# Two-layer trunk with stick-breaking, latent and retention branches and squared-ReLU MLP

A Trainium2 kernel in Tile, and a series of changes to it. Each change is traced through the code, then its result is given.

The kernel runs two layers, each with three token-mixing branches, gates, an output product and an MLP whose down products are partly done by a Strassen scheme. `Weights` streams weight chunks and blocks by DMA into raw buffers, splits each unit into a high and a low `float32r` part in four `his`/`los` pairs, and hands them to TensorE. Most activations live in tiles of 42 `slot` tags, taken and returned through `get` and `put`; the `work` and `aT` tags serve attention first and MLP weight blocks afterwards. Every tag of `sb` and `psum` has one slot, granted at a tile's first write once the previous tile of the tag has had its last access. Semaphores follow from the recorded reads and writes, and manual `NoSync` edges only shape the order of issue.

## The inputs

The reference program's inputs, by name, type and shape:

~~~text
x: float32 [1, 512, 1024]
positions: int32 [1, 512]
norm_mix_g: float32 [2, 1024]
w_in: float32 [2, 1024, 7328]
mla_q_norm_g: float32 [2, 384]
mla_w_uq: float32 [2, 384, 768]
mla_kv_norm_g: float32 [2, 256]
mla_w_ukv: float32 [2, 256, 1024]
ret_norm_g: float32 [2, 512]
w_branch: float32 [2, 3, 512, 1024]
w_out: float32 [2, 1024, 1024]
norm_mlp_g: float32 [2, 1024]
w_up: float32 [2, 1024, 4096]
w_down: float32 [2, 4096, 1024]
final_norm_g: float32 [1024]
~~~

## The kernel

This version passes the check below. Parts that the changes do not touch are left out, as marked.

~~~python
from collections import deque
from contextlib import ExitStack
import numpy as np
import concourse.bass as bass
import concourse.tile as tile
from concourse import mybir
from concourse._compat import with_exitstack
F32 = mybir.dt.float32
R = mybir.dt.float32r
I32 = mybir.dt.int32
AF = mybir.ActivationFunctionType
ALU = mybir.AluOpType
AX = mybir.AxisListType
P = 128
D = 1024
S = 512
DEPTH = 2
EPS = 1e-6
NT = S // P
KD = D // P
DFF = 4096
HEADS = 8
PAIRS = HEADS // 2
MASK = -1e30
GATE_RUN = (2, 2, 4)
SC = 96.0**-0.5
C_C, C_KPE, C_SBQ, C_SBK, C_SBV = 0, 640, 672, 1184, 1696
C_RQ, C_RK, C_RV, C_RG, C_GATE = 2208, 2720, 3232, 3744, 4256
K_ID, K_STRICT, K_CAUSAL = 0, 128, 256
K_DEC = 384
K_XI = K_DEC + HEADS * P
K_ZETA = K_XI + PAIRS * P
K_CD = K_ZETA + HEADS
K_FREQ = K_CD + PAIRS
K_END = K_FREQ + 32
G_MIX, G_MLP, G_CQ, G_CKV, G_RET, G_FIN, G_END = 0, 16, 32, 38, 42, 50, 58
class Weights:
    def __init__(self, nc, raws, his, los, ahead):
# ... lines 39 to 44 left out
        self.queues = {"c": deque(), "p": deque()}
        self.pools = {"c": deque(raws), "p": deque()}
        self.retired = []
        self.bufs = {}
        self.n_split = 0
        self.n_take = 0
# ... lines 51 to 54 left out
    def chunk(self, srcs, k, cols, units):
        c = len(self.chunks)
        self.chunks.append((srcs, k, cols))
        self.left.append(len(units))
        self.queues["c"].append(c)
        for u in units:
            self.units.append((c, u))
    def block(self, kind, srcs):
        c = len(self.chunks)
        self.chunks.append((srcs, 4, 512))
        self.left.append(None)
        self.queues[kind].append(c)
        return c
    def product(self, fn, last):
        self.units.append((None, (fn, last)))
    def raw(self, c):
        _, k, cols = self.chunks[c]
        return self.bufs[c][1][:, : k * cols].rearrange("p (k c) -> p k c", c=cols)
    def part(self, c, u):
        b = self.bufs[c][1]
        return b[u] if isinstance(b, tuple) else b[:, u * 1024 : (u + 1) * 1024]
    def load(self, kind):
        c = self.queues[kind].popleft()
        self.bufs[c] = (kind, self.pools[kind].popleft())
        if self.left[c] is not None:
            view = self.raw(c)
            for src, col in self.chunks[c][0]:
                self.nc.sync.dma_start(view[:, :, col : col + src.shape[2]], src)
            return
        srcs = self.chunks[c][0]
        if len(srcs) == 1:
            b = self.bufs[c][1]
            if isinstance(b, tuple):
                for u in range(2):
                    self.nc.sync.dma_start(self.wide(b[u]), srcs[0][:, 2 * u : 2 * u + 2])
            else:
                self.nc.sync.dma_start(b[:, :2048].rearrange("p (k c) -> p k c", c=512), srcs[0])
            return
        for n, src in enumerate(srcs):
            for u in range(2):
                self.late(
                    self.nc.gpsimd.dma_start(
                        self.wide(self.part(c, u)),
                        src[:, 2 * u : 2 * u + 2],
                        **({"accum_op": ALU.add} if n else {}),
                    )
                )
    @staticmethod
    def wide(a):
        return a.rearrange("p (k c) -> p k c", c=512)
    def first(self, engine):
        c = self.queues["c"].popleft()
        self.bufs[c] = ("c", self.pools["c"].popleft())
        view = self.raw(c)
        (src, _), k = self.chunks[c][0][0], self.chunks[c][1]
        self.nc.sync.dma_start(view[:, : k // 2], src[:, : k // 2])
        engine.dma_start(view[:, k // 2 :], src[:, k // 2 :])
    def feed(self):
        for kind in ("c", "p"):
            while self.queues[kind] and self.pools[kind]:
                self.load(kind)
    def release(self, c):
        kind, b = self.bufs.pop(c)
        if any(b is r for r in self.retired):
            return
        self.pools[kind].append(b)
        self.feed()
    def split(self):
        nc = self.nc
        u = self.n_split
        c, what = self.units[u]
        s = self.free.popleft()
        self.slot[u] = s
        self.n_split += 1
        if c is None:
            fn, last = what
            src = fn()
            hi, lo = self.his[s][:, :1024], self.los[s][:, :1024]
            nc.scalar.copy(hi, src)
            nc.vector.tensor_sub(lo, src, hi.bitcast(F32))
            self.views[u] = (self.wide(hi), self.wide(lo))
            if last is not None:
                self.release(last)
            return
        k0, k1, c0, c1, form = what
        src = self.raw(c)[:, k0:k1, c0:c1]
        nk, w = k1 - k0, c1 - c0
        if form is None:
            hi = self.his[s][:, : nk * w].rearrange("p (k c) -> p k c", c=w)
            lo = self.los[s][:, : nk * w].rearrange("p (k c) -> p k c", c=w)
            self.last = (nc.scalar.copy(hi, src).ins, nc.vector.tensor_sub(lo, src, hi.bitcast(F32)).ins)
        elif form == "kv":
            hi = self.his[s][:, : nk * w].rearrange("p (k c) -> p k c", c=w)
            lo = self.los[s][:, : nk * w].rearrange("p (k c) -> p k c", c=w)
            for k in range(nk):
# ... lines 150 to 152 left out
                nc.vector.tensor_sub(lo[:, k].rearrange("p (s h d) -> p h s d", s=2, d=64), a, b.bitcast(F32))
        else:
            w = 128
            hi = self.his[s][:, : nk * w].rearrange("p (k c) -> p k c", c=w)
            lo = self.los[s][:, : nk * w].rearrange("p (k c) -> p k c", c=w)
            if form == 0:
                parts = [(0, 0, 96), (96, 80, 16), (112, 64, 16)]
            else:
                parts = [(64, 0, 64), (0, 64, 32), (32, 80, 16), (48, 64, 16)]
            for dst, at, n in parts:
# ... lines 163 to 171 left out
    def pump(self):
        while self.free and self.n_split < min(len(self.units), self.n_take + self.ahead):
            self.split()
    def take(self, n=1):
        while self.n_split < self.n_take + n:
            self.split()
        got = list(range(self.n_take, self.n_take + n))
        self.n_take += n
        self.pump()
        return got, [self.views[u] for u in got]
    def done(self, got):
        for u in got:
            del self.views[u]
            self.free.append(self.slot.pop(u))
@with_exitstack
def trunk_kernel(
# ... lines 188 to 198 left out
    w_down: bass.AP,
    consts: bass.AP,
    out: bass.AP,
):
    nc = tc.nc
    sb = ctx.enter_context(tc.tile_pool(name="sb", bufs=1))
    psum = ctx.enter_context(tc.tile_pool(name="psum", bufs=1, space=bass.MemoryType.PSUM))
    dram = ctx.enter_context(tc.tile_pool(name="dram", bufs=1, space=bass.MemoryType.DRAM))
    def buf(name, shape, dt=F32):
        return sb.tile(shape, dt, name=name, tag=name)
    N_SLOTS = 42
    slots = deque(range(N_SLOTS))
    owner = {}
    def get(dtype=F32):
        i = slots.popleft()
        t = sb.tile([P, 512], dtype, name=f"slot{i}", tag=f"slot{i}")
        owner[id(t)] = (i, t)
        return t
    def get2():
        return get(R), get(R)
    def put(*ts):
        for t in ts:
            slots.append(owner.pop(id(t))[0])
    xh = [buf(f"xh{k}", [P, S], R) for k in range(KD)]
    xl = [buf(f"xl{k}", [P, S], R) for k in range(KD)]
    put(*(get() for _ in range(N_SLOTS)))
    extra = buf("extra", [P, 1024])
    work = deque()
    hold = {}
    def attention_buffers():
        work.extend(buf(f"work{i}", [P, 2, 512]) for i in range(3))
        hold["aT"] = buf("aT", [P, 5, 512])
    def mlp_buffers():
        work.clear()
        a = hold["wide"] = buf("aT", [P, 2048])
        w = [buf(f"work{i}", [P, 1024]) for i in range(3)] + [extra]
        W.pools["c"].append(a)
        pairs = [(w[0], w[1]), (w[2], w[3])]
        hold["pairs"] = pairs
        W.pools["p"].extend(pairs)
        W.feed()
    raws = [buf(f"raw{i}", [P, 2048]) for i in range(2)]
    his = [buf(f"whi{i}", [P, 1024], R) for i in range(4)]
    los = [buf(f"wlo{i}", [P, 1024], R) for i in range(4)]
    W = Weights(nc, raws, his, los, ahead=2)
    W.late = lambda i: tc.add_manual_dep(i.ins, pows[-1].name, order, reason="in the order of the program")
    zt = deque(psum.tile([P, 2, 512], F32, name=f"z{i}", tag=f"z{i}") for i in range(2))
    tt = deque(psum.tile([P, 512], F32, name=f"t{i}", tag=f"t{i}") for i in range(2))
    dt = deque(psum.tile([P, 512], F32, name=f"d{i}", tag=f"d{i}")[:, :] for i in range(2))
    spare = [z[:, e] for z in zt for e in range(2)]
    def rot(q):
        t = q.popleft()
        q.append(t)
        return t
    phase = {"set": None, "first": None, "all": []}
    order = mybir.DependencyInfo(mybir.DependencyClass.NoSync, mybir.DependencyReason.DATA)
    def use_set(name):
        if phase["set"] == name:
            return
        pre = nc.scalar.preload_act_table_set(name).ins
        for i in phase["all"]:
            tc.add_manual_dep(pre, i.name, order, reason="table set")
        phase.update(set=name, first=pre, all=[])
    def table(out, in_, func, **kw):
        i = nc.scalar.activation(out, in_, func, **kw).ins
        tc.add_manual_dep(i, phase["first"].name, order, reason="table set")
        phase["all"].append(i)
# ... lines 266 to 270 left out
    def defer(fn, delay=0):
        later.append((clock["t"] + delay, fn))
    def run_later():
        while later and later[0][0] <= clock["t"]:
            later.popleft()[1]()
    def flush():
        while later:
            later.popleft()[1]()
    def dense_psum():
        while not dt:
            later.popleft()[1]()
        return dt.popleft()
    def lend():
        if not lent:
            lent.append(True)
            dt.extend(spare)
    def reclaim():
        lent.clear()
        while not all(any(t is q for q in dt) for t in spare):
            later.popleft()[1]()
        own = [t for t in dt if not any(t is q for q in spare)]
        dt.clear()
        dt.extend(own)
    def evacuate(ps, fn):
        def go():
            fn()
            dt.append(ps)
        defer(go)
# ... lines 299 to 313 left out
    def finish():
        flush()
        while live:
            a = live[0]
            for y in a[0]:
                assert not isinstance(y, str) or y in ready, y
            live.popleft()
# ... lines 321 to 332 left out
    def planes(ap, k):
        return ap.rearrange("(k p) c -> p k c", p=P)
    def plan_T(ap, width=256):
        v = planes(ap, 0)
        nk, cols = v.shape[1], v.shape[2]
        for c in range(0, cols, width):
            w = min(width, cols - c)
            step = 1024 // nk
            W.chunk([(v[:, :, c : c + w], 0)], nk, w, [(0, nk, a, a + min(step, w - a), None) for a in range(0, w, step)])
    def plan_N(ap, width=256):
        v = planes(ap, 0)
        nk, cols = v.shape[1], v.shape[2]
        for c in range(0, cols, width):
            W.chunk([(v[:, :, c : c + width], 0)], nk, width, [(0, nk // 2, 0, width, None), (nk // 2, nk, 0, width, None)])
    def plan_wide(ap):
        v = planes(ap, 0)
        for k in range(0, KD, 4):
            W.chunk([(v[:, k : k + 4], 0)], 4, 512, [(0, 2, 0, 512, None), (2, 4, 0, 512, None)])
    def plan_strassen(ap):
# ... lines 352 to 357 left out
        b21 = W.block("c", [w21])
        def add(dst, a, b, u):
            d = W.part(dst, u)
            nc.vector.tensor_add(d, W.part(a, u), W.part(b, u))
            return d
        def plain(c, last=True):
            for u in range(2):
                W.product(lambda u=u: W.part(c, u), c if u and last else None)
# ... lines 366 to 374 left out
    def plan():
        for l in range(DEPTH):
            wi = w_in[l]
            plan_T(wi[:, C_SBQ : C_SBQ + 256], 128 if l == 0 else 256)
            plan_T(wi[:, C_SBK : C_SBK + 256])
            plan_N(wi[:, C_SBV : C_SBV + 256])
            v = planes(wi[:, C_SBV + 256 : C_SBV + 512], 0)
            kp = planes(wi[:, C_KPE : C_KPE + 32], 0)
            W.chunk([(v[:, 0:6], 0), (kp[:, 0:6], 256)], 6, 288, [(0, 3, 0, 288, None), (3, 6, 0, 288, None)])
            W.chunk([(v[:, 6:8], 0), (kp[:, 6:8], 256)], 2, 288, [(0, 2, 0, 288, None)])
            plan_T(wi[:, C_SBQ + 256 : C_SBQ + 512])
            plan_T(wi[:, C_SBK + 256 : C_SBK + 512])
            plan_T(wi[:, C_C : C_C + 640])
            plan_wide(wi[:, C_RV : C_RV + 512])
            plan_wide(wi[:, C_RG : C_RG + 512])
            uq = planes(mla_w_uq[l], 0)
            ukv = planes(mla_w_ukv[l], 0)
            def plan_uq(h0):
                W.chunk([(uq[:, :, h0 * 96 : h0 * 96 + 384], 0)], 3, 384, [(0, 3, 96 * e, 96 * e + 96, e % 2) for e in range(4)])
            def plan_ukv(i):
                W.chunk([(ukv[:, :, i * 512 : i * 512 + 512], 0)], 2, 512, [(0, 2, 0, 512, "kv")])
            plan_ukv(0)
            plan_uq(0)
            plan_ukv(1)
            plan_uq(4)
            def plan_gates(n):
                for m in range(0, KD, GATE_RUN[n]):
                    w = GATE_RUN[n] * P
                    plan_T(wi[:, C_GATE + n * D + m * P : C_GATE + n * D + m * P + w])
                    plan_T(w_branch[l, n][:, m * P : m * P + w])
            plan_gates(1)
            plan_wide(wi[:, C_RQ : C_RQ + 512])
            plan_wide(wi[:, C_RK : C_RK + 512])
            plan_gates(0)
            plan_gates(2)
            plan_T(w_out[l])
            for g in range(4):
                plan_T(w_up[l][:, g * D : g * D + D])
                if g < 3:
                    plan_strassen(w_down[l][g * D : g * D + D, :])
                    continue
                for _ in range(2 if l == DEPTH - 1 else 1):
                    plan_T(w_down[l][g * D : g * D + D, :])
    ident = buf("ident", [P, P])
    strict = buf("strict", [P, P])
    causal = buf("causal", [P, P])
    decay = buf("decay", [P, 2, PAIRS * P])
    xi = buf("xi", [P, PAIRS, P])
    zeta = buf("zeta", [P, HEADS])
    cdec = buf("cdec", [P, PAIRS])
    freq = buf("freq", [P, 32])
    gain = buf("gain", [P, G_END])
    rhalf = buf("rhalf", [P, DEPTH * 4])
    ones = buf("ones", [P, 1])
    mhalf = buf("mhalf", [P, HEADS])
    cos = buf("cos", [P, NT, 32])
    sin = buf("sin", [P, NT, 32])
    base = buf("base", [P, NT, 64])
    rcos = buf("rcos", [P, NT, 32])
    rsin = buf("rsin", [P, NT, 32])
    rstd_b = buf("rstd_b", [P, S])
    rkv_b = buf("rkv_b", [P, S])
    small = deque(buf(f"small{i}", [P, HEADS]) for i in range(10))
    posf = buf("posf", [P, NT])
    kpe = buf("kpe", [P, NT, 32])
    kna = buf("kna", [P, NT, 32])
    x_dram = [xT.rearrange("(k p) t -> k p t", p=P)]
    x_dram += [dram.tile([KD, P, S], F32, name=f"x_dram{l}", tag=f"x_dram{l}") for l in range(1, DEPTH)]
    pows = []
    def tiny():
        return rot(small)
    def to_rstd(ms, n, width, power=-0.5):
        a = tiny()
        nc.vector.tensor_scalar(a[:, :width], ms, 1.0 / n, EPS, op0=ALU.mult, op1=ALU.add)
        r = tiny()
        pows.append(nc.gpsimd.tensor_tensor(r[:, :width], a[:, :width], mhalf[:, :width], op=ALU.pow).ins)
        return r
    def token_sums(parts, n=NT):
        ps = rot(tt)
        for t in range(n):
            for i, a in enumerate(parts):
                nc.tensor.matmul(
                    ps[:, t : t + 1], a[:, t * P : (t + 1) * P], ones, start=(i == 0), stop=(i == len(parts) - 1)
                )
        return ps[:, :n]
    def row_sums(ps, sq):
        nc.tensor.matmul(ps, ones.to_broadcast([P, P]), sq, start=True, stop=True)
    def spread_to(ps, r, n=NT):
        for t in range(n):
            nc.tensor.matmul(
                ps[:, t * P : (t + 1) * P], r[:, t : t + 1].to_broadcast([P, P]), ident, start=True, stop=True
            )
    def spread(r, dst):
        ps = rot(tt)
        spread_to(ps, r)
        nc.vector.tensor_copy(dst, ps)
    def split_to(hi, lo, src, g=None):
        if g is None:
            nc.scalar.copy(hi, src)
            nc.vector.tensor_sub(lo, src, hi.bitcast(F32))
        else:
            nc.scalar.activation(hi, src, AF.Copy, scale=g)
            nc.vector.scalar_tensor_tensor(lo, in0=src, scalar=g, in1=hi.bitcast(F32), op0=ALU.mult, op1=ALU.subtract)
    def mm_T(ps, wh, wl, xs):
        n = len(xs)
        for k in range(n):
            h, o = xs[k]
            w = h.shape[-1]
            nc.tensor.matmul(ps[:, :w], wh[k], h, start=(k == 0), stop=False)
# ... lines 484 to 486 left out
    def mm_N(ps, wh, wl, xs, t):
        n = len(xs)
        N = ps.shape[-1]
        tok = slice(t * P, (t + 1) * P)
        for k in range(n):
            h, o = xs[k][0][:, tok], xs[k][1][:, tok]
            nc.tensor.matmul(ps, h, wh[k], start=(k == 0), stop=False)
            nc.tensor.matmul(ps, h, wl[k], start=False, stop=False)
            nc.tensor.matmul(ps, o, wh[k], start=False, stop=(k == n - 1))
            if k % 2 == 1 or k == n - 1:
                yield (2 if k % 2 == 1 else 1) * 3 * N * 0.425
    X = [(xh[k], xl[k]) for k in range(KD)]
    class Later:
        def __init__(self, parts, n, cols=slice(0, S)):
            self.parts, self.n, self.cols = parts, n, cols
        def __len__(self):
            return self.n
        def __getitem__(self, k):
            while not isinstance(self.parts.get(k), tuple):
                later.popleft()[1]()
            return tuple(a[:, self.cols] for a in self.parts[k])
    def tile_T(xs, evac):
        got, [(hi, lo)] = W.take()
        ps = dense_psum()
        nk = len(xs)
        yield from mm_T(ps, [hi[:, k] for k in range(nk)], [lo[:, k] for k in range(nk)], xs)
        W.done(got)
        evacuate(ps, lambda: evac(ps))
    def tiles_N(n_units, evac):
# ... lines 516 to 518 left out
        N = wh[0].shape[-1]
# ... lines 520 to 560 left out
    def get_A(e, j):
        aT = hold["aT"]
        if e == 0:
            return aT[:, j, j * P :]
        return aT[:, 4 - j, : 512 - j * P]
    def mask(z, i, m):
        d = z[:, :, i * P : (i + 1) * P]
        nc.vector.tensor_add(d, d, m.unsqueeze(1).to_broadcast([P, 2, P]))
    def transposed_A(i, a):
        for e in range(2):
            ps = rot(tt)
            for m in range(i + 1):
                j = m if e == 0 else i - m
                nc.tensor.transpose(ps[:, m * P : (m + 1) * P], a[:, e, j * P : (j + 1) * P], ident)
            put_A(i, e, ps)
    def weighted(p, v, put_y):
# ... lines 577 to 588 left out
        put_y(ps)
    def pairs_pipeline(first, second, last, need):
        units = [(p, i) for p in range(PAIRS) for i in range(NT)]
        n = len(units) + 2
# ... lines 593 to 606 left out
    def stick_breaking(qT, kT, v, yb):
        def first(p, i):
            z = rot(zt)
            N = (i + 1) * P
            M = max(N, 256)
            tok = slice(i * P, (i + 1) * P)
            for e in range(2):
                nc.tensor.matmul(z[:, e, :M], qT[p][e][:, tok], kT[p][e][:, :M], start=True, stop=False)
                nc.tensor.matmul(z[:, e, :M], qT[p][2 + e][:, tok], kT[p][e][:, :M], start=False, stop=True)
            mask(z, i, strict)
            a = work.popleft()
            rest = []
            for e in range(2):
                rest.append(get())
                table(rest[e][:, :N], z[:, e, :N], AF.Sigmoid, scale=-1.0)
            table(a[:, :, :N], z[:, :, :N], AF.Sigmoid)
            for e in range(2):
                u = rest[e][:, :N][:, ::-1]
                nc.vector.tensor_tensor_scan(u, u, ones.to_broadcast([P, N]), 1.0, ALU.mult, ALU.mult)
                nc.vector.tensor_mul(a[:, e, : N - 1], a[:, e, : N - 1], rest[e][:, 1:N])
            put(*rest)
            return a
        def last(p):
            put(*qT.pop(p), *kT.pop(p))
            yb[p] = get()
            weighted(p, v, lambda ps: nc.scalar.copy(yb[p], ps))
            if p == PAIRS - 1:
                put(*v)
        def need(p):
            return f"sb{p}"
        yield from pairs_pipeline(first, transposed_A, last, need)
    def latent(qT, kT, v, ya):
        def first(p, i):
            z = rot(zt)
            N = (i + 1) * P
            for e in range(2):
                h = 2 * p + e
                nc.tensor.matmul(z[:, e, :N], qT[h][:, i * P : (i + 1) * P], kT[h][:, :N], start=True, stop=True)
            mask(z, i, causal)
            a = work.popleft()
            m = tiny()
            nc.vector.tensor_reduce(m[:, 0:2], z[:, :, :N], axis=AX.X, op=ALU.max, negate=True)
            s = tiny()
            for e in range(2):
                table(a[:, e, :N], z[:, e, :N], AF.Exp, bias=m[:, e : e + 1], accum_out=s[:, e : e + 1])
            r = tiny()
            nc.vector.reciprocal(r[:, 0:2], s[:, 0:2])
            for e in range(2):
                nc.vector.tensor_scalar_mul(a[:, e, :N], a[:, e, :N], r[:, e : e + 1])
            return a
# ... lines 657 to 663 left out
        def need(p):
            return f"mla{p}"
        yield from pairs_pipeline(first, transposed_A, last, need)
    def retention(l, rq, rk, rv, rg, yc):
        temps = deque(hold["aT"][:, r] for r in range(5))
        st = [{} for _ in range(NT)]
        def tget():
            return temps.popleft() if temps else get()
        def tput(*ts):
            for t in ts:
                if id(t) in owner:
                    put(t)
                else:
                    temps.append(t)
# ... lines 678 to 750 left out
        def norms(t):
# ... lines 752 to 763 left out
            var = tiny()
            nc.vector.tensor_reduce(var, q.rearrange("p (h d) -> p h d", h=HEADS), axis=AX.X, op=ALU.add)
            r = to_rstd(var, 64, HEADS)
            table(q, rg[t], AF.Tanh, scale=0.5)
            nc.vector.scalar_tensor_tensor(q, in0=q, scalar=1.0, in1=rg[t], op0=ALU.add, op1=ALU.mult)
            put(rg[t])
            dv = d.rearrange("p (h d) -> p h d", h=HEADS)
            nc.vector.tensor_mul(dv, dv, r.unsqueeze(2).to_broadcast([P, HEADS, 64]))
            nc.vector.tensor_mul(d, d, q)
            tput(q)
        def store(t):
            d = st[t]["d"]
            ps = rot(tt)
            for p in range(PAIRS):
                nc.tensor.transpose(ps[:, p * P : (p + 1) * P], d[:, p * P : (p + 1) * P], ident)
            for p in range(PAIRS):
                split_to(
                    yc[p][0][:, t * P : (t + 1) * P],
# ... lines 782 to 788 left out
        for t in range(NT):
            steps.append((scores, t))
            if t + 1 < NT:
                steps.append((transposes, t + 1))
            if t:
                steps.append((store, t - 1))
            steps.append((outputs, t))
            steps.append((norms, t))
        steps.append((store, NT - 1))
        states = [get(), get()]
        for state in states:
            nc.gpsimd.memset(state, 0.0)
        transposes(0)
        for i, (step, t) in enumerate(steps):
            yield (i + 1) / len(steps)
            step(t)
        put(*states)
    def setup():
        plan()
        xs = [get() for _ in range(KD)]
        nc.scalar.dma_start(gain, gains)
        nc.sync.dma_start(xs[0], x_dram[0][0])
        W.first(nc.scalar)
        for k in range(1, KD):
            nc.sync.dma_start(xs[k], x_dram[0][k])
        W.feed()
        posi = buf("posi", [P, NT], I32)
        nc.gpsimd.dma_start(posi, positions)
        nc.gpsimd.dma_start(ident, consts[:, K_ID : K_ID + P])
        nc.gpsimd.dma_start(freq, consts[:, K_FREQ : K_FREQ + 32])
        nc.vector.memset(ones, 1.0)
        nc.vector.memset(mhalf, -0.5)
        for k in range(KD):
            split_to(xh[k], xl[k], xs[k], gain[:, G_MIX + k : G_MIX + k + 1])
        nc.scalar.activation(rhalf, gain[:, G_RET : G_RET + 8], AF.Copy, scale=0.5)
        def constants():
            made = [
                nc.gpsimd.dma_start(strict, consts[:, K_STRICT : K_STRICT + P]),
                nc.gpsimd.dma_start(causal, consts[:, K_CAUSAL : K_CAUSAL + P]),
                nc.gpsimd.dma_start(decay.rearrange("p e c -> p (e c)"), consts[:, K_DEC : K_DEC + 1024]),
                nc.gpsimd.dma_start(xi.rearrange("p a c -> p (a c)"), consts[:, K_XI : K_XI + 512]),
                nc.gpsimd.dma_start(zeta, consts[:, K_ZETA : K_ZETA + HEADS]),
                nc.gpsimd.dma_start(cdec, consts[:, K_CD : K_CD + PAIRS]),
            ]
            for i in made:
                tc.add_manual_dep(i.ins, box["pow"].name, order, reason="behind the first loads")
        box = {}
        def stat_first():
            for k in range(KD):
                i = nc.scalar.activation(xs[k], xs[k], AF.Square).ins
                tc.add_manual_dep(i, W.last[0].name, order, reason="after the first products' operands")
                if k:
                    nc.vector.tensor_add(xs[0], xs[0], xs[k])
            box["next"] = to_rstd(token_sums([xs[0]]), D, NT)
            put(*xs)
            box["pow"] = pows[-1]
            constants()
        def tables():
            use_set("trig_and_small")
            a = get()
            i = nc.vector.tensor_copy(posf, posi).ins
            tc.add_manual_dep(i, W.last[1].name, order, reason="after the first products' operands")
            ang, n, r = a[:, 0:128], a[:, 128:256], a[:, 256:384]
            nc.vector.tensor_mul(
                ang.rearrange("p (t f) -> p t f", t=NT),
                posf.unsqueeze(2).to_broadcast([P, NT, 32]),
                freq.unsqueeze(1).to_broadcast([P, NT, 32]),
            )
            magic = 12582912.0
            nc.vector.tensor_scalar(n, ang, float(np.float32(1 / (2 * np.pi))), magic, op0=ALU.mult, op1=ALU.add)
            nc.vector.tensor_scalar_sub(n, n, magic)
            rest = 2 * np.pi
            parts = []
            for bits in (5, 13, 21):
                c = np.floor(rest * 2.0**bits) / 2.0**bits
                parts.append(float(c))
                rest -= c
            parts.append(float(np.float32(rest)))
            src = ang
            for c in parts:
                nc.vector.scalar_tensor_tensor(r, in0=n, scalar=-c, in1=src, op0=ALU.mult, op1=ALU.add)
                src = r
            lim = 3.1415925
            nc.vector.tensor_scalar(r, r, -lim, lim, op0=ALU.max, op1=ALU.min)
            table(sin.rearrange("p t f -> p (t f)"), r, AF.Sin)
            nc.scalar.activation(r, r, AF.Abs)
            nc.vector.tensor_scalar(r, r, -1.0, float(np.float32(np.pi / 2)), op0=ALU.mult, op1=ALU.add)
            table(cos.rearrange("p t f -> p (t f)"), r, AF.Sin)
            for i, (src, f) in enumerate(((cos, SC), (cos, SC), (sin, -SC), (sin, SC))):
                nc.vector.tensor_scalar_mul(base[:, :, 16 * i : 16 * i + 16], src[:, :, ::2], f)
            put(a)
        defer(stat_first, 9000)
        box["tables"] = tables
        return box
    def layer(l, box):
        held = {}
        def token_scale():
            r = box.pop("next")
            keep = held["rstd"] = buf(f"rstd_{l}", [P, NT])
            nc.vector.tensor_copy(keep, r[:, :NT])
            spread(keep, rstd_b)
        def rope_scale():
            if l == 0:
                box.pop("tables")()
            use_set("sigmoid_and_others")
            for dst, src in ((rcos, cos), (rsin, sin)):
                nc.vector.tensor_mul(dst, src, held["rstd"].unsqueeze(2).to_broadcast([P, NT, 32]))
# ... lines 896 to 921 left out
        def scaled_copy(dst, ps, t):
            nc.scalar.activation(dst, ps, AF.Copy, scale=held["rstd"][:, t : t + 1])
# ... lines 924 to 930 left out
        def put_v2(ps, t):
            scaled_copy(sv[t][:, 256:512], ps[:, 0:256], t)
            scaled_copy(kpe[:, t], ps[:, 256:288], t)
# ... lines 934 to 955 left out
            def go():
                ps = rot(tt)
                for t in range(NT):
                    nc.tensor.transpose(ps[:, t * P : (t + 1) * P], tmp[:, t * P : (t + 1) * P], ident)
                nc.scalar.copy(krot, ps)
                put(tmp)
# ... lines 962 to 1025 left out
        CQ = [cs[i] for i in range(3)]
        CKV = [cs[i] for i in (3, 4)]
        def put_mq(h):
            def go(ps):
                mq[h] = get()
                nc.vector.tensor_mul(mq[h], ps, tabs[h % 2])
                if h % 2:
                    ready.add(f"mla{h // 2}")
# ... lines 1034 to 1037 left out
                def go(ps):
                    for h, r in ((2 * p, slice(0, 64)), (2 * p + 1, slice(64, 128))):
                        o = slice(64, 128) if h % 2 == 0 else slice(0, 64)
                        mk[h] = get()
                        nc.vector.tensor_mul(mk[h][r], ps[r], rkv_b[r])
                        nc.scalar.copy(mk[h][o], krot[o])
# ... lines 1044 to 1074 left out
        def free_c(which):
            for i in which:
                for a in cs.pop(i):
                    put(a)
# ... lines 1079 to 1082 left out
        merged = {}
        def gates(n, ys, first, last):
            zs = []
            for m in range(0, KD, GATE_RUN[n]):
                def put_gate(ps):
                    z = get()
                    nc.vector.tensor_mul(z, ps, rstd_b)
                    table(z, z, AF.Tanh, scale=0.5)
                    zs.append(z)
# ... lines 1092 to 1119 left out
        def free_y(ys):
            for hi, lo in ys.values():
                put(hi, lo)
        def split_yb():
            for p in range(PAIRS):
                y = yb[p]
                yb[p] = get2()
                split_to(*yb[p], y)
                put(y)
# ... lines 1129 to 1133 left out
        def put_rot(dst):
            def go(ps, t):
                A, B = get(), get()
# ... lines 1137 to 1146 left out
        for dst in (rq, rk):
            yield from tiles_wide(put_rot(dst))
        defer(lambda: ready.add("ret"))
        yield ("finish",)
        yc = {p: get2() for p in range(PAIRS)}
        yield ("start", retention(l, rq, rk, rv, rg, yc), 44000)
        yield from gates(0, ya, False, False)
        yield ("finish",)
        ready.discard("ret")
        for p in range(PAIRS):
            ready.discard(f"sb{p}")
            ready.discard(f"mla{p}")
# ... lines 1159 to 1162 left out
        def reload():
            for k in range(KD):
                xm[k] = get()
                nc.gpsimd.dma_start(xm[k], x_dram[l][k])
        yield from gates(2, yc, False, True)
        defer(lambda: free_y(yc))
        defer(reload)
        stats = {}
        def new_x(m, g):
            q = get()
            nc.scalar.activation(q, xm[m], AF.Square)
            split_to(xh[m], xl[m], xm[m], gain[:, g + m : g + m + 1])
            if "s" not in stats:
                stats["s"] = q
            else:
                nc.vector.tensor_add(stats["s"], stats["s"], q)
                put(q)
        def put_out(m):
            def go(ps):
                nc.vector.tensor_add(xm[m], xm[m], ps)
                new_x(m, G_MLP + l * KD)
            return go
        M = Later(merged, KD)
        for m in range(KD):
            yield from tile_T(M, put_out(m))
        def free_M():
            for hi, lo in merged.values():
                put(hi, lo)
        defer(free_M)
        rstd2_b = rkv_b
        scale = {}
        def stat_mlp():
            keep = scale["+"] = buf(f"rmlp_{l}", [P, NT])
            nc.vector.tensor_scalar(keep, token_sums([stats["s"]]), 1.0 / D, EPS, op0=ALU.mult, op1=ALU.add)
            put(stats.pop("s"))
            nc.vector.reciprocal(keep, keep)
            minus = scale["-"] = buf(f"nmlp_{l}", [P, NT])
            nc.vector.tensor_scalar_mul(minus, keep, -1.0)
            spread(keep, rstd2_b)
        defer(stat_mlp, 3500)
        hid = {}
        def put_up(m):
            def go(ps):
                hi, lo = get2()
                h = get()
                nc.scalar.activation(h, ps, AF.Relu)
                nc.vector.tensor_mul(h, h, h)
                split_to(hi, lo, h)
                put(h)
                hid[m] = (hi, lo)
            return go
        def put_down(m, final):
            def go(ps):
                t = get()
                nc.vector.tensor_mul(t, ps, rstd2_b)
                nc.vector.tensor_add(xm[m], xm[m], t)
                put(t)
                if final:
                    new_x(m, G_MIX + (l + 1) * KD)
                    nc.gpsimd.dma_start(x_dram[l + 1][m], xm[m])
                    put(xm.pop(m))
            return go
        def put_last(m, c):
            def go(ps):
# ... lines 1227 to 1231 left out
                nc.scalar.activation(v, v, AF.Copy, scale=gain[:, G_FIN + m : G_FIN + m + 1])
                if m == KD - 1:
                    stats["t"] = q
                elif "s" not in stats:
                    stats["s"] = q
                else:
                    nc.vector.tensor_add(stats["s"][:, :256], stats["s"][:, :256], q[:, :256])
                    put(q)
            return go
        def output(c):
            s, t = stats.pop("s"), stats.pop("t")
            r = to_rstd(token_sums([s, t], 2), D, 2)
            ps = rot(tt)
            spread_to(ps, r, 2)
            for m in range(KD):
                nc.vector.tensor_mul(xm[m][:, c], xm[m][:, c], ps[:, :256])
                nc.sync.dma_start(out[m * P : (m + 1) * P, c], xm[m][:, c])
            put(s, t)
        acc = {}
        def strassen():
# ... lines 1252 to 1273 left out
            def block(t, i):
                return [H[t, i, q] for q in range(2)]
            def ready_early():
                split_part("P1", block(0, 0), False)
                s = [get() for _ in range(2)]
                for q in range(2):
                    nc.vector.tensor_sub(s[q], H[0, 0, q], H[1, 0, q])
                split_part("P7", s)
# ... lines 1282 to 1296 left out
            def take_banks(name):
                banks[name] = [dense_psum() for _ in range(2)]
# ... lines 1299 to 1333 left out
            def give(bank):
                def go():
                    dt.extend(banks.pop(bank))
                return go
            for m in range(KD):
                yield from tile_T(X, put_h(m))
                if m == 3:
# ... lines 1341 to 1346 left out
            defer(add_to("D", 1, 1, "-"))
            defer(lambda: split_part("P4", block(1, 1)))
            need("P6", parts)
            yield from product("P6", "B", False, False)
            defer(add_to("B", 1, 0, "+"))
            defer(lambda: split_part("P5", block(1, 0)))
            need("P4", parts)
            yield from product("P4", "D", False, True)
            defer(add_to("D", 1, 0, "+"))
            defer(give("D"))
            defer(lambda: split_part("P2", block(0, 1), False))
            need("P5", parts)
            yield from product("P5", "B", False, False)
# ... lines 1360 to 1363 left out
            defer(add_to("A", 0, 0, "+"))
            defer(give("A"))
            need("P3", parts)
            yield from product("P3", "B", False, True)
            defer(add_to("B", 0, 1, "-"))
            defer(give("B"))
        def need(name, parts):
            while name not in parts:
                later.popleft()[1]()
        def fold(m):
            def go():
                ps = rot(tt)
                for t in range(NT):
                    a = acc[t, m // 4][:, m % 4 * P : (m % 4 + 1) * P]
                    nc.tensor.transpose(ps[:, t * P : (t + 1) * P], a, ident)
                nc.vector.tensor_add(xm[m], xm[m], ps)
                if m % 4 == 3:
                    put(*(acc.pop((t, m // 4)) for t in range(NT)))
            return go
        for g in range(4):
            if g < 3:
                if g == 2 and l < DEPTH - 1:
                    W.retired.extend(hold["pairs"])
                yield from strassen()
                continue
            for m in range(KD):
                defer(fold(m), 3000 + 4000 * m)
            if l < DEPTH - 1:
                W.retired.append(hold["wide"])
            for m in range(KD):
                yield from tile_T(X, put_up(m))
            if (l, g) == (DEPTH - 1, 3):
                for hf in range(2):
                    c = slice(hf * 256, hf * 256 + 256)
                    for m in range(KD):
                        yield from tile_T(Later(hid, KD, c), put_last(m, c))
                    defer(lambda c=c: output(c))
                return
            for m in range(KD):
                yield from tile_T(Later(hid, KD), put_down(m, g == 3))
            def free_h(hs):
                for hi, lo in hs:
                    put(hi, lo)
            hs = [hid.pop(k) for k in range(KD)]
            defer(lambda hs=hs: free_h(hs))
        def stat_next():
            box["next"] = to_rstd(token_sums([stats["s"]]), D, NT)
            put(stats.pop("s"))
        defer(stat_next, 3500)
    box = setup()
    def trunk():
        for l in range(DEPTH):
            yield from layer(l, box)
    drive(trunk())
    finish()
def _constants():
# ... lines 1420 to 1422 left out
    c[:, K_ID : K_ID + P] = np.eye(P, dtype=f)
    c[:, K_STRICT : K_STRICT + P] = np.where(i[None] < i[:, None], 0.0, MASK)
    c[:, K_CAUSAL : K_CAUSAL + P] = np.where(i[None] <= i[:, None], 0.0, MASK)
    lg = np.log1p(-np.exp2(f(-5.0) - np.arange(HEADS, dtype=f))).astype(f)
    diff = (i[None, :] - i[:, None]).astype(f)
    for h in range(HEADS):
        e, p = h % 2, h // 2
        d = np.where(diff >= 0, np.exp(np.maximum(diff, f(0)) * lg[h]), f(0)) * f(0.125)
        a = K_DEC + (e * PAIRS + p) * P
        c[:, a : a + P] = d
        a = K_XI + p * P
        c[e * 64 : (e + 1) * 64, a : a + P] = np.exp((i + 1).astype(f) * lg[h])[None]
        c[:, K_ZETA + h] = np.exp((P - 1 - i).astype(f) * lg[h]) * f(0.125)
# ... lines 1436 to 1438 left out
_INS = [
# ... lines 1440 to 1442 left out
_OUTS = [((1024, 512), "float32")]
# ... lines 1444 to 1451 left out
def kernel(**inputs):
# ... lines 1453 to 1459 left out
    for name, a in _layout({n: inputs[n] for n in _INS}).items():
        arrays[f"in_{name}_dram"] = a
        args.append(nc.dram_tensor(f"in_{name}_dram", a.shape, _mybir.dt.from_np(a.dtype), kind="ExternalInput").ap())
    for i, (shape, dtype) in enumerate(_OUTS):
        dt = _mybir.dt.from_np(_np.dtype(dtype))
        args.append(nc.dram_tensor(f"out_{i}_dram", shape, dt, kind="ExternalOutput").ap())
# ... lines 1466 to 1471 left out
~~~

## The check

Each version is built for the chip and then run in the instruction-level simulator with its race detector on. The run must end, and the outputs must be finite and agree with the reference within bounds. A version can fail by a data race (a PSUM bank conflict among them), a semaphore race, a deadlock, NaN or inf, wrong values, a read of memory that it has not written, or a refusal by the build. The simulator fills memory that was never written with NaN and refuses most reads of bytes that still belong to an earlier tile. Tile gives a tile its slot at its first write; tiles of one tag take their slots in the order in which the code first writes them, while other ready work may be reordered; a deadlock over slots is found when the kernel is built.

## Change 1, to the kernel above

~~~diff
--- before.py
+++ after.py
@@ -92,23 +92,16 @@
             return
         for n, src in enumerate(srcs):
             for u in range(2):
-                self.late(
-                    self.nc.gpsimd.dma_start(
-                        self.wide(self.part(c, u)),
-                        src[:, 2 * u : 2 * u + 2],
-                        **({"accum_op": ALU.add} if n else {}),
-                    )
+                self.nc.gpsimd.dma_start(
+                    self.wide(self.part(c, u)),
+                    src[:, 2 * u : 2 * u + 2],
+                    **({"accum_op": ALU.add} if n else {}),
                 )
     @staticmethod
     def wide(a):
         return a.rearrange("p (k c) -> p k c", c=512)
-    def first(self, engine):
-        c = self.queues["c"].popleft()
-        self.bufs[c] = ("c", self.pools["c"].popleft())
-        view = self.raw(c)
-        (src, _), k = self.chunks[c][0][0], self.chunks[c][1]
-        self.nc.sync.dma_start(view[:, : k // 2], src[:, : k // 2])
-        engine.dma_start(view[:, k // 2 :], src[:, k // 2 :])
+    def dma(self):
+        self.load("c")
     def feed(self):
         for kind in ("c", "p"):
             while self.queues[kind] and self.pools[kind]:
@@ -221,7 +214,6 @@
             slots.append(owner.pop(id(t))[0])
     xh = [buf(f"xh{k}", [P, S], R) for k in range(KD)]
     xl = [buf(f"xl{k}", [P, S], R) for k in range(KD)]
-    put(*(get() for _ in range(N_SLOTS)))
     extra = buf("extra", [P, 1024])
     work = deque()
     hold = {}
@@ -241,7 +233,6 @@
     his = [buf(f"whi{i}", [P, 1024], R) for i in range(4)]
     los = [buf(f"wlo{i}", [P, 1024], R) for i in range(4)]
     W = Weights(nc, raws, his, los, ahead=2)
-    W.late = lambda i: tc.add_manual_dep(i.ins, pows[-1].name, order, reason="in the order of the program")
     zt = deque(psum.tile([P, 2, 512], F32, name=f"z{i}", tag=f"z{i}") for i in range(2))
     tt = deque(psum.tile([P, 512], F32, name=f"t{i}", tag=f"t{i}") for i in range(2))
     dt = deque(psum.tile([P, 512], F32, name=f"d{i}", tag=f"d{i}")[:, :] for i in range(2))
@@ -440,14 +431,13 @@
     kna = buf("kna", [P, NT, 32])
     x_dram = [xT.rearrange("(k p) t -> k p t", p=P)]
     x_dram += [dram.tile([KD, P, S], F32, name=f"x_dram{l}", tag=f"x_dram{l}") for l in range(1, DEPTH)]
-    pows = []
     def tiny():
         return rot(small)
     def to_rstd(ms, n, width, power=-0.5):
         a = tiny()
         nc.vector.tensor_scalar(a[:, :width], ms, 1.0 / n, EPS, op0=ALU.mult, op1=ALU.add)
         r = tiny()
-        pows.append(nc.gpsimd.tensor_tensor(r[:, :width], a[:, :width], mhalf[:, :width], op=ALU.pow).ins)
+        nc.gpsimd.tensor_tensor(r[:, :width], a[:, :width], mhalf[:, :width], op=ALU.pow)
         return r
     def token_sums(parts, n=NT):
         ps = rot(tt)
@@ -807,31 +797,26 @@
         plan()
         xs = [get() for _ in range(KD)]
         nc.scalar.dma_start(gain, gains)
-        nc.sync.dma_start(xs[0], x_dram[0][0])
-        W.first(nc.scalar)
-        for k in range(1, KD):
+        for k in range(KD):
             nc.sync.dma_start(xs[k], x_dram[0][k])
+            if k == 0:
+                W.dma()
         W.feed()
         posi = buf("posi", [P, NT], I32)
         nc.gpsimd.dma_start(posi, positions)
         nc.gpsimd.dma_start(ident, consts[:, K_ID : K_ID + P])
         nc.gpsimd.dma_start(freq, consts[:, K_FREQ : K_FREQ + 32])
+        nc.gpsimd.dma_start(strict, consts[:, K_STRICT : K_STRICT + P])
+        nc.gpsimd.dma_start(causal, consts[:, K_CAUSAL : K_CAUSAL + P])
+        nc.gpsimd.dma_start(decay.rearrange("p e c -> p (e c)"), consts[:, K_DEC : K_DEC + 1024])
+        nc.gpsimd.dma_start(xi.rearrange("p a c -> p (a c)"), consts[:, K_XI : K_XI + 512])
+        nc.gpsimd.dma_start(zeta, consts[:, K_ZETA : K_ZETA + HEADS])
+        nc.gpsimd.dma_start(cdec, consts[:, K_CD : K_CD + PAIRS])
         nc.vector.memset(ones, 1.0)
         nc.vector.memset(mhalf, -0.5)
         for k in range(KD):
             split_to(xh[k], xl[k], xs[k], gain[:, G_MIX + k : G_MIX + k + 1])
         nc.scalar.activation(rhalf, gain[:, G_RET : G_RET + 8], AF.Copy, scale=0.5)
-        def constants():
-            made = [
-                nc.gpsimd.dma_start(strict, consts[:, K_STRICT : K_STRICT + P]),
-                nc.gpsimd.dma_start(causal, consts[:, K_CAUSAL : K_CAUSAL + P]),
-                nc.gpsimd.dma_start(decay.rearrange("p e c -> p (e c)"), consts[:, K_DEC : K_DEC + 1024]),
-                nc.gpsimd.dma_start(xi.rearrange("p a c -> p (a c)"), consts[:, K_XI : K_XI + 512]),
-                nc.gpsimd.dma_start(zeta, consts[:, K_ZETA : K_ZETA + HEADS]),
-                nc.gpsimd.dma_start(cdec, consts[:, K_CD : K_CD + PAIRS]),
-            ]
-            for i in made:
-                tc.add_manual_dep(i.ins, box["pow"].name, order, reason="behind the first loads")
         box = {}
         def stat_first():
             for k in range(KD):
@@ -841,8 +826,6 @@
                     nc.vector.tensor_add(xs[0], xs[0], xs[k])
             box["next"] = to_rstd(token_sums([xs[0]]), D, NT)
             put(*xs)
-            box["pow"] = pows[-1]
-            constants()
         def tables():
             use_set("trig_and_small")
             a = get()
~~~

This change drops the `W.late` edges on the block DMAs, replaces `W.first` by a plain `load`, removes the opening `get`/`put` pass over the slots, and loads the constants in `setup`. Two things are to be checked: whether each `accum_op` DMA still follows the plain write of its half and earlier `work` readers, and whether the `slot` tiles need nothing from the removed pass.

For each source `n` and half `u` of a block with two sources, `load` issues one gpsimd DMA into `self.wide(self.part(c, u))`: `n = 0` copies and `n = 1` adds into the same bytes. The Trainium skill ("DMA: Bandwidth & Descriptors") says that such an add must wait for the earlier DMA's semaphore, because a shared queue does not order the two. The recorded write-after-write on the tile supplies that wait. The dropped `W.late` edge was `NoSync` and protected no bytes. A new `work` tile shares its tag's one slot with the old one, so its first block write waits until the old tile has had its last access. `W.retired.extend(hold["pairs"])` still keeps layer 1 blocks out of layer 0's pairs.

The removed pass popped slots 0 to 41 and appended them in the same order. It wrote nothing, so no slot was granted, and each later `get` makes its own tile. `W.dma()` fills the same first chunk as before, and the six constants are now written in `setup`, ahead of every reader.

Verdict: it passes the check.

Result: the version passed the check.

## Change 2, on top of change 1

~~~diff
--- before.py
+++ after.py
@@ -226,7 +226,6 @@
         w = [buf(f"work{i}", [P, 1024]) for i in range(3)] + [extra]
         W.pools["c"].append(a)
         pairs = [(w[0], w[1]), (w[2], w[3])]
-        hold["pairs"] = pairs
         W.pools["p"].extend(pairs)
         W.feed()
     raws = [buf(f"raw{i}", [P, 2048]) for i in range(2)]
@@ -431,13 +430,14 @@
     kna = buf("kna", [P, NT, 32])
     x_dram = [xT.rearrange("(k p) t -> k p t", p=P)]
     x_dram += [dram.tile([KD, P, S], F32, name=f"x_dram{l}", tag=f"x_dram{l}") for l in range(1, DEPTH)]
+    pows = []
     def tiny():
         return rot(small)
     def to_rstd(ms, n, width, power=-0.5):
         a = tiny()
         nc.vector.tensor_scalar(a[:, :width], ms, 1.0 / n, EPS, op0=ALU.mult, op1=ALU.add)
         r = tiny()
-        nc.gpsimd.tensor_tensor(r[:, :width], a[:, :width], mhalf[:, :width], op=ALU.pow)
+        pows.append(nc.gpsimd.tensor_tensor(r[:, :width], a[:, :width], mhalf[:, :width], op=ALU.pow).ins)
         return r
     def token_sums(parts, n=NT):
         ps = rot(tt)
@@ -806,17 +806,22 @@
         nc.gpsimd.dma_start(posi, positions)
         nc.gpsimd.dma_start(ident, consts[:, K_ID : K_ID + P])
         nc.gpsimd.dma_start(freq, consts[:, K_FREQ : K_FREQ + 32])
-        nc.gpsimd.dma_start(strict, consts[:, K_STRICT : K_STRICT + P])
-        nc.gpsimd.dma_start(causal, consts[:, K_CAUSAL : K_CAUSAL + P])
-        nc.gpsimd.dma_start(decay.rearrange("p e c -> p (e c)"), consts[:, K_DEC : K_DEC + 1024])
-        nc.gpsimd.dma_start(xi.rearrange("p a c -> p (a c)"), consts[:, K_XI : K_XI + 512])
-        nc.gpsimd.dma_start(zeta, consts[:, K_ZETA : K_ZETA + HEADS])
-        nc.gpsimd.dma_start(cdec, consts[:, K_CD : K_CD + PAIRS])
         nc.vector.memset(ones, 1.0)
         nc.vector.memset(mhalf, -0.5)
         for k in range(KD):
             split_to(xh[k], xl[k], xs[k], gain[:, G_MIX + k : G_MIX + k + 1])
         nc.scalar.activation(rhalf, gain[:, G_RET : G_RET + 8], AF.Copy, scale=0.5)
+        def constants():
+            made = [
+                nc.gpsimd.dma_start(strict, consts[:, K_STRICT : K_STRICT + P]),
+                nc.gpsimd.dma_start(causal, consts[:, K_CAUSAL : K_CAUSAL + P]),
+                nc.gpsimd.dma_start(decay.rearrange("p e c -> p (e c)"), consts[:, K_DEC : K_DEC + 1024]),
+                nc.gpsimd.dma_start(xi.rearrange("p a c -> p (a c)"), consts[:, K_XI : K_XI + 512]),
+                nc.gpsimd.dma_start(zeta, consts[:, K_ZETA : K_ZETA + HEADS]),
+                nc.gpsimd.dma_start(cdec, consts[:, K_CD : K_CD + PAIRS]),
+            ]
+            for i in made:
+                tc.add_manual_dep(i.ins, box["pow"].name, order, reason="behind the first loads")
         box = {}
         def stat_first():
             for k in range(KD):
@@ -1175,10 +1180,10 @@
         rstd2_b = rkv_b
         scale = {}
         def stat_mlp():
+            r = to_rstd(token_sums([stats["s"]]), D, NT)
+            put(stats.pop("s"))
             keep = scale["+"] = buf(f"rmlp_{l}", [P, NT])
-            nc.vector.tensor_scalar(keep, token_sums([stats["s"]]), 1.0 / D, EPS, op0=ALU.mult, op1=ALU.add)
-            put(stats.pop("s"))
-            nc.vector.reciprocal(keep, keep)
+            nc.vector.tensor_copy(keep, r[:, :NT])
             minus = scale["-"] = buf(f"nmlp_{l}", [P, NT])
             nc.vector.tensor_scalar_mul(minus, keep, -1.0)
             spread(keep, rstd2_b)
@@ -1365,8 +1370,6 @@
             return go
         for g in range(4):
             if g < 3:
-                if g == 2 and l < DEPTH - 1:
-                    W.retired.extend(hold["pairs"])
                 yield from strassen()
                 continue
             for m in range(KD):
~~~

This change restores `pows` and the function `constants` in place of direct loads, computes `keep` in `stat_mlp` through `to_rstd`, and stops retiring `hold["pairs"]`. Two things are to be checked: whether `strict`, `causal`, `decay`, `xi`, `zeta` and `cdec` are written before they are read, and whether the old `pairs` tiles have their last access before the next layer's `work` tiles are first written.

The only DMAs into `strict`, `causal`, `decay`, `xi`, `zeta` and `cdec` now stand in `constants`. `stat_first` ends at `put(*xs)`, and no line of `setup` calls `constants`, so `mask(z, i, strict)` reads bytes never written. `keep` is wrong too: it has power -0.5, where squaring an unscaled `Relu` needs -1. The second place is met first, because scheduling stops while slots are handed out.

`plan` queues both layers' blocks. In layer 0's third `strassen`, `release` returns `(w[0], w[1])` to `pools["p"]`, and `feed` puts a layer 1 block into those old tiles. Layer 1's new `work0` shares the tag's one slot; its first `table` write into `a` waits for the old tile's last access. That access is in `split` of a layer 1 unit, through `src = fn()`, and the unit needs a `his` tile. Eight `w_up` units pass through the four `his` tiles first, read by `tile_T(X, put_h(m))`. `X` comes from `new_x`, hence from `merged`, hence from the attention that needs `a`. The circle is closed, and `work1` waits likewise.

Verdict: it deadlocks.

Result: the version deadlocked.

~~~text
DeadlockException: Deadlock detected!
Tile work0_6327 (needed by I-6747, InstActivation from kernel.py::253) is waiting for a slot of tag 'work0' (without tag= or offset=, a tile's tag is its name) of pool 'sb' (bufs=1); all of that tag's slots are held by work0_3411.
Tile work1_6328 (needed by I-6787, InstActivation from kernel.py::253) is waiting for a slot of tag 'work1' (without tag= or offset=, a tile's tag is its name) of pool 'sb' (bufs=1); all of that tag's slots are held by work1_3412.
Tile slot21_7880 (needed by I-7882, InstTensorCopy from kernel.py::1031) is waiting for a slot of tag 'slot21' (without tag= or offset=, a tile's tag is its name) of pool 'sb' (bufs=1); all of that tag's slots are held by slot21_6323.
[cut]
~~~

## Change 3, to the kernel above

~~~diff
--- before.py
+++ after.py
@@ -92,12 +92,10 @@
             return
         for n, src in enumerate(srcs):
             for u in range(2):
-                self.late(
-                    self.nc.gpsimd.dma_start(
-                        self.wide(self.part(c, u)),
-                        src[:, 2 * u : 2 * u + 2],
-                        **({"accum_op": ALU.add} if n else {}),
-                    )
+                self.nc.gpsimd.dma_start(
+                    self.wide(self.part(c, u)),
+                    src[:, 2 * u : 2 * u + 2],
+                    **({"accum_op": ALU.add} if n else {}),
                 )
     @staticmethod
     def wide(a):
~~~

This change issues the block DMAs in `load` directly on the gpsimd queue, without the `self.late` edge that placed each behind the latest instruction in `pows`. Two things are to be checked: whether each DMA with `accum_op` still runs after the plain write of the same half, and whether the DMAs into the `work` tiles can get their slots without a cycle through gpsimd's other instructions.

For a two-source block, `load` walks `n` and then `u`. The `n = 0` DMA writes `self.wide(self.part(c, u))`, and the `n = 1` DMA adds into those same bytes with `accum_op`. The Trainium skill ("DMA: Bandwidth & Descriptors") states that an accumulate reads its destination and must wait for the earlier DMA's semaphore. Both DMAs name one tile, so the recorded write-after-write makes the second wait for the first's full count. `self.late` only added a `NoSync` edge to `pows[-1]`, an order of issue that covered no bytes of the block.

A new `work` tile gets the tag's single slot once every access of the old tile is over. The old attention tile is read by `transposed_A`, and `mlp_buffers` runs `work.clear()` before `W.feed()`. From layer 0's third `strassen` on, `W.retired.extend(hold["pairs"])` makes `release` return early for layer 0's pairs, so no layer 1 block enters an old pair. The slot waits of these DMAs therefore point back to earlier lines, as does what gpsimd's `ALU.pow` needs. Taking an edge away adds no wait, so no circle forms.

Verdict: it passes the check.

Result: the version passed the check.

## Change 4, on top of change 1

~~~diff
--- before.py
+++ after.py
@@ -226,7 +226,6 @@
         w = [buf(f"work{i}", [P, 1024]) for i in range(3)] + [extra]
         W.pools["c"].append(a)
         pairs = [(w[0], w[1]), (w[2], w[3])]
-        hold["pairs"] = pairs
         W.pools["p"].extend(pairs)
         W.feed()
     raws = [buf(f"raw{i}", [P, 2048]) for i in range(2)]
@@ -1175,10 +1174,10 @@
         rstd2_b = rkv_b
         scale = {}
         def stat_mlp():
+            r = to_rstd(token_sums([stats["s"]]), D, NT)
+            put(stats.pop("s"))
             keep = scale["+"] = buf(f"rmlp_{l}", [P, NT])
-            nc.vector.tensor_scalar(keep, token_sums([stats["s"]]), 1.0 / D, EPS, op0=ALU.mult, op1=ALU.add)
-            put(stats.pop("s"))
-            nc.vector.reciprocal(keep, keep)
+            nc.vector.tensor_copy(keep, r[:, :NT])
             minus = scale["-"] = buf(f"nmlp_{l}", [P, NT])
             nc.vector.tensor_scalar_mul(minus, keep, -1.0)
             spread(keep, rstd2_b)
@@ -1365,8 +1364,6 @@
             return go
         for g in range(4):
             if g < 3:
-                if g == 2 and l < DEPTH - 1:
-                    W.retired.extend(hold["pairs"])
                 yield from strassen()
                 continue
             for m in range(KD):
~~~

This change computes `keep` in `stat_mlp` through `to_rstd` and a copy in place of the scaled sum and reciprocal, and no longer retires the pair buffers before the third `strassen`. Two things are to be checked: whether `keep` holds the power of the mean square that the squared Relu requires, and whether the old `pairs` tiles have their last access before the next layer's `work` tiles are first written.

`to_rstd` raises the mean square plus `EPS` to `mhalf`, which is -0.5, and `keep` is now a copy of that. `new_x` scales `xh` by `gain` alone, and `put_up` squares the `Relu` of the unscaled sum, so the factor still owed in `put_down` is the rstd squared, power -1. `rstd2_b` is thus wrong, but wrong values need a run, whereas slots are handed out while the kernel is built.

`plan` queues the blocks of kind `p` of both layers in `queues["p"]`. In layer 0's third `strassen`, `release` appends `(w[0], w[1])` to `pools["p"]`, and `feed` loads a layer 1 block into them. Layer 1's `work0` has the same tag with `bufs=1`. Its first write, `table` into `a`, waits for the old tile's last access. That access happens in `split` of a layer 1 unit, via `src = fn()`, bound for one of four `his` tiles. The eight `w_up` units ahead occupy those tiles until `tile_T(X, put_h(m))` has read them. `X` needs `new_x`, `merged` and finally the attention that writes `a`. `work0` and `work1` both wait on themselves.

Verdict: it deadlocks.

Result: the version deadlocked.

~~~text
DeadlockException: Deadlock detected!
Tile work0_6333 (needed by I-6753, InstActivation from kernel.py::253) is waiting for a slot of tag 'work0' (without tag= or offset=, a tile's tag is its name) of pool 'sb' (bufs=1); all of that tag's slots are held by work0_3417.
Tile work1_6334 (needed by I-6793, InstActivation from kernel.py::253) is waiting for a slot of tag 'work1' (without tag= or offset=, a tile's tag is its name) of pool 'sb' (bufs=1); all of that tag's slots are held by work1_3418.
Tile slot21_7886 (needed by I-7888, InstTensorCopy from kernel.py::1025) is waiting for a slot of tag 'slot21' (without tag= or offset=, a tile's tag is its name) of pool 'sb' (bufs=1); all of that tag's slots are held by slot21_6329.
[cut]
~~~

## Change 5, to the kernel above

~~~diff
--- before.py
+++ after.py
@@ -816,6 +816,12 @@
         nc.gpsimd.dma_start(posi, positions)
         nc.gpsimd.dma_start(ident, consts[:, K_ID : K_ID + P])
         nc.gpsimd.dma_start(freq, consts[:, K_FREQ : K_FREQ + 32])
+        nc.gpsimd.dma_start(strict, consts[:, K_STRICT : K_STRICT + P])
+        nc.gpsimd.dma_start(causal, consts[:, K_CAUSAL : K_CAUSAL + P])
+        nc.gpsimd.dma_start(decay.rearrange("p e c -> p (e c)"), consts[:, K_DEC : K_DEC + 1024])
+        nc.gpsimd.dma_start(xi.rearrange("p a c -> p (a c)"), consts[:, K_XI : K_XI + 512])
+        nc.gpsimd.dma_start(zeta, consts[:, K_ZETA : K_ZETA + HEADS])
+        nc.gpsimd.dma_start(cdec, consts[:, K_CD : K_CD + PAIRS])
         nc.vector.memset(ones, 1.0)
         nc.vector.memset(mhalf, -0.5)
         for k in range(KD):
~~~

This change adds loads of `strict`, `causal`, `decay`, `xi`, `zeta` and `cdec` to `setup`, while `constants` still loads the same six buffers later. Two things are to be checked: whether the second write of each buffer is ordered against the first write and every read, and whether the edges from `constants` to `box["pow"]` form no cycle with the added DMAs on the gpsimd queue.

Each of the six buffers is one tile made once by `buf`, and both DMAs into it read the same columns, such as `consts[:, K_STRICT : K_STRICT + P]`. The first DMA is traced in `setup`. The second is traced in `constants`, which `stat_first` calls after `defer(stat_first, 9000)` has queued it. The recorded accesses make the second write wait for the first one to complete and for any read traced between them. Reads traced after it, such as `mask(z, i, strict)`, wait for its semaphore. A read on either side of the second write sees the same values.

`box["pow"]` is `pows[-1]`, the gpsimd `tensor_tensor` in `to_rstd`. It reads `a` and `mhalf`; `a` comes from `token_sums([xs[0]])`, whose operands are `xs` and `ones`. None of the six buffers is among its inputs. The added DMAs are traced before it, carry no manual edge, and are the first writes of their tiles. The edges in `constants` place only the second DMAs behind the pow. All dependences run forward from `setup` to `constants`, so no circle exists.

Verdict: it passes the check.

Result: the version passed the check.
